# A change to a kernel

A Trainium2 kernel in Tile. Each change is traced through the code before it is run; then its result is given, and at the end why.

## The inputs

From the reference program:

~~~python
D_MODEL = 1024
BATCH = 1
SEQ = 1024
DEPTH = 1
N_MIXERS = 2
EPS = 1e-6
GDN_QK_HEADS = 8
GDN_V_HEADS = 16
GDN_HEAD_DIM = 128
GDN_CONV = 4
GDN_CHUNK = 64
GDN_QK_W = GDN_QK_HEADS * GDN_HEAD_DIM
GDN_V_W = GDN_V_HEADS * GDN_HEAD_DIM
GDN_CONV_W = 2 * GDN_QK_W + GDN_V_W
GDN_IN = GDN_CONV_W + GDN_V_W + 2 * GDN_V_HEADS
NSA_HEADS = 16
NSA_GROUPS = 4
NSA_HPG = NSA_HEADS // NSA_GROUPS
NSA_HEAD_DIM = 64
NSA_CMP_LEN = 32
NSA_CMP_STRIDE = 16
NSA_SLC_LEN = 64
NSA_TOP_K = 8
NSA_WINDOW = 512
NSA_QBLOCK = 128
NSA_Q_W = NSA_HEADS * NSA_HEAD_DIM
NSA_KV_W = NSA_GROUPS * NSA_HEAD_DIM
NSA_IN = 2 * NSA_Q_W + 6 * NSA_KV_W + 3 * NSA_HEADS
REL_BUCKETS = 32
REL_MAX_DIST = 128
NEG_INF = -1e30
N_HEADS_A = 4
HEAD_DIM_A = 64
W_A = N_HEADS_A * 2 * HEAD_DIM_A
N_HEADS_B = 4
HEAD_DIM_B = D_MODEL // 8
W_B = N_HEADS_B * HEAD_DIM_B
CONV_W = 4
Q_BLOCK = 128
MLSTM_CHUNK = 64
N_IN = 4 * W_A + 5 * W_B + 2 * N_HEADS_B + 2 * D_MODEL
_drawn_inputs = setup_inputs
def setup_inputs(seed=0):
    out = dict(first_inputs(seed))
    for name, value in second_inputs(seed + 1).items():
        if name != "x":
            out[name + "_2"] = value
    return out
def setup_inputs(seed=0):
    import zlib
    import numpy as np
    out = dict(_drawn_inputs(seed))
    spreads = {}
    factors = {'ada_b': 3.06}
    for name, (base, spread) in spreads.items():
        noise = np.random.default_rng([zlib.crc32(name.encode()), seed]).standard_normal(out[name].shape)
        drawn = base * np.exp(spread * noise) if base else spread * noise
        out[name] = jnp.asarray(drawn.astype(out[name].dtype))
    for name, factor in factors.items():
        out[name] = (out[name] * factor).astype(out[name].dtype)
    return out
~~~

## The kernel

This version passes the check below. Parts that the changes do not touch are left out, as marked.

~~~python
from collections import deque
from contextlib import ExitStack
import concourse.bass as bass
import concourse.tile as tile
from concourse import mybir
F32 = mybir.dt.float32
F32R = mybir.dt.float32r
AF = mybir.ActivationFunctionType
OP = mybir.AluOpType
PSUM = bass.MemoryType.PSUM
DRAM = bass.MemoryType.DRAM
T = 1024
# ... lines 13 to 24 left out
class Pace:
    ENGINES = ("tensor", "vector", "scalar", "gpsimd", "sync")
    def __init__(self):
        self.t = dict.fromkeys(self.ENGINES, 0.0)
        self.dma = 0.0
        self.slots, self.seen, self.count = {}, {}, {}
        self.table = self.group = None
# ... lines 32 to 49 left out
    def ready(self, eng, boxes, write):
        r = 0.0
        for tile_, p0, p1, f0, f1 in boxes:
            for a in tile_:
                if a[0] < p1 and p0 < a[1] and a[2] < f1 and f0 < a[3]:
                    t = max(a[4], a[5]) if write else a[4]
                    if a[6] != eng:
                        r = max(r, t + self.latency(a[6], eng))
                    elif eng != "tensor":
                        r = max(r, a[4] + SELF.get(eng, 0.0))
        return r
    def there(self, ap, write=True):
        return self.ready(None, [self.box(ap)], write)
    def latency(self, src, dst):
        return 0.27 if dst == "tensor" else 0.2 if src == "tensor" else 0.14
    def note(self, eng, boxes, t, write):
        for tile_, p0, p1, f0, f1 in boxes:
            if write:
                tile_[:] = [a for a in tile_ if not (p0 <= a[0] and a[1] <= p1 and f0 <= a[2] and a[3] <= f1)]
                tile_.append([p0, p1, f0, f1, t, 0.0, eng])
                continue
            for a in tile_:
                if a[:4] == [p0, p1, f0, f1] and a[6] == eng:
                    a[5] = max(a[5], t)
                    break
            else:
                tile_.append([p0, p1, f0, f1, 0.0, t, eng])
    def cost(self, eng, op, outs, ins, args):
        n = 1
        for _, c in outs[0].ap[1:]:
            n *= c
        k = n / 1000
        if eng == "tensor":
            if op == "transpose":
                return 0.85 * k
# ... lines 85 to 91 stand in the diff
            return max(0.42 * k, 0.84e-3 * m) if ins[0].dtype == F32R else max(1.68 * k, 1.68e-3 * m)
        if eng == "vector":
            return 0.07 + 1.04 * k + (0.06 if op == "scalar_tensor_tensor" else 0)
        if eng == "scalar":
            f = args.get("func", None)
            load = 0.0
            if f is not None and f not in (AF.Copy, AF.Square, AF.Identity):
                g = AF.Exp if f == AF.Exp else f
                load = 0.0 if g == self.table else 1.28
                self.table = g
            return load + (0.15 if len(ins) > 1 else 0.08) + 0.83 * k + (0.09 if len(outs) > 1 else 0)
        if op == "memset":
            return 0.05 + 0.83 * k
        return 0.6 + 1.7 * k if op == "tensor_scalar" else 0.15 + 2.1 * k
    def plan(self, eng, args, kw):
        aps = [a for a in (*args, *kw.values()) if isinstance(a, bass.AP)]
        outs = [kw["out"] if "out" in kw else aps[0]]
        ins = [a for a in aps if a is not outs[0]]
        if kw.get("accum_out") is not None:
            outs.append(kw["accum_out"])
            ins = [a for a in ins if a is not outs[1]]
        box = lambda x: [b for b in map(self.box, x) if b]
        bo, bi = box(outs), box(ins)
        psum = box([a for a in ins if bass.MemoryType.PSUM in str(a.space)])
        return outs, ins, bo, bi, max(self.ready(eng, bo + psum, True), self.ready(eng, bi, False))
    def issue(self, eng, op, args, kw, plan):
        outs, ins, bo, bi, ready = plan
        start = max(self.t[eng], ready)
        if op == "dma_start":
            n = 4
            for _, c in outs[0].ap:
# ... lines 123 to 125 left out
            end = self.dma + 1.0
        else:
            f = dict(func=args[2]) if op == "activation" else {}
            end = self.t[eng] = start + self.cost(eng, op, outs, ins, f)
        src = "dma" if op == "dma_start" else eng
        self.note(src, bo, end, True)
        self.note(src, bi, end, False)
        return start, end
class Engine:
    def __init__(self, net, name, eng):
        self.net, self.name, self.eng = net, name, eng
    def __getattr__(self, op):
        f = getattr(self.eng, op)
        def run(*args, **kw):
            net, pace = self.net, self.net.pace
            plan = pace.plan(None if self.name == "sync" else self.name, args, kw)
            if net.auto:
                start = max(plan[-1], pace.t[self.name]) if BUSY else plan[-1]
                slack = SLACK[self.name] + (net.es if self.name != "tensor" else 0)
                while start > pace.t["tensor"] + slack and net.fill():
                    pass
                if start > pace.t["tensor"] + slack:
                    if self.name == "tensor":
                        pace.t["tensor"] = start
                    net.defer()
            r = f(*args, **kw)
            x = pace.issue(self.name, op, args, kw, plan)
            if PROBE is not None:
                PROBE[r.ins.name] = (self.name, op, *x, plan[-1])
            return r
        return run
# ... lines 157 to 165 stand in the diff
SLK = (1.0, 0.4, 0.5, 0.0)
class Paced:
    def __init__(self, net, nc):
        self.nc = nc
        for e in Pace.ENGINES:
            setattr(self, e, Engine(net, e, getattr(nc, e)))
    def __getattr__(self, name):
        return getattr(self.nc, name)
class Work:
    def __init__(self, net, slack):
        self.q, self.net, self.slack = deque(), net, slack
    def extend(self, items):
        for f, eng, *cond in items:
            if not isinstance(eng, str):
                nm = f.__code__.co_names
                eng = "vector" if "vector" in nm else "scalar" if "scalar" in nm else "gpsimd" if "gpsimd" in nm else "vector"
            self.q.append((f, eng, *cond, *[None] * (2 - len(cond))))
    def due(self, force):
        f, eng, after, stage = self.q[0]
        if stage and stage not in self.net.past:
            return False
        pace = self.net.pace
        t = pace.t["tensor"]
        if force:
            return True
        if pace.t[eng] > t + self.slack:
            return False
        ap = after and after()
        return ap is None or pace.there(ap) <= (max(t, pace.t[eng]) if self is self.net.hot else t)
    def run(self, force=False):
        n = 0
        while self.q and self.due(force):
            self.q.popleft()[0]()
            n += 1
            if force:
                break
        return n
    def flush(self):
        while self.q:
            self.q.popleft()[0]()
class Net:
    def __init__(self, ctx, tc, ins, out):
        self.ctx, self.tc = ctx, tc
        self.pace, self.auto, self.slack = Pace(), False, 0.0
        self.nc = Paced(self, tc.nc)
        self.i, self.out = ins, out
        pool = lambda **kw: ctx.enter_context(tc.tile_pool(**kw))
        self.cp = pool(name="consts", bufs=1)
        self.hp = pool(name="acts", bufs=16)
        self.wp = pool(name="weights", bufs=3)
        self.dp = pool(name="scratch", bufs=1, space=DRAM)
        self.pp = pool(name="pproj", bufs=2, space=PSUM)
        self.gp = pool(name="psmall", bufs=2, space=PSUM)
        self.gs = pool(name="pscan", bufs=2, space=PSUM)
        self.queue = deque()
        self.cur = self.parked = None
        self.hot, self.cold, self.side, self.lazy = (Work(self, x) for x in SLK)
        self.order = [self.cold, self.hot, self.side, self.lazy]
# ... lines 224 to 229 stand in the diff
    def pss(self, name):
        return self.gs.tile([128, 512], F32, name=name, tag="s")
    def act_slot(self, name):
        return self.hp.tile([128, 1024], F32R, name=name, tag="H")
    def big(self, tag):
        return self.sp.tile([128, 1024], F32, name=tag, tag=tag, bufs=2)
    def const(self, shape, name, dt=F32):
        return self.cp.tile(shape, dt, name=name)
    def split_lo(self, lo, full, hi, eng=None):
        if eng is None:
            t = self.pace.t
            eng = self.nc.gpsimd if t["gpsimd"] + self.pen < max(t["vector"], t["tensor"]) else self.nc.vector
        eng.tensor_tensor(lo, full, hi.bitcast(F32), OP.subtract)
    def step(self):
        auto, self.auto = self.auto, False
        self.n += 1
        t = self.pace.t["tensor"]
        if self.cur is None and self.queue:
            self.cur = self.queue.popleft()
        for job in (self.parked, self.cur):
            if job is None:
                continue
            try:
                if (next(job.gen) == "blocked" and job is self.cur and self.parked is None and self.queue
                        and ("scan", 0) not in self.past):
                    self.parked, self.cur = job, None
            except StopIteration:
                job.done = True
                if job is self.cur:
                    self.cur = None
# ... lines 260 to 262 left out
        if not n and t == self.pace.t["tensor"]:
            for w in self.order[:3]:
                if w.run(True):
# ... lines 266 to 269 left out
    def defer(self):
        auto, self.auto = self.auto, False
        n = sum(w.run() for w in self.order)
# ... lines 273 to 285 left out
    def wait(self, job):
        n = self.n
        while not job.ready:
# ... lines 289 to 291 left out
    def drain(self, work):
        while work.q:
            self.step()
        return ()
    def need(self, job):
        while not job.done:
# ... lines 298 to 312 left out
    def whi(self, i):
        if i < len(self.wseq) and not {"hi", "pair"} & self.wseq[i].keys():
# ... lines 315 to 317 left out
            if s["m"] == 32:
                s["pair"] = t[:, :64 * s["n"]].rearrange("p (k x c) -> p k x c", x=2, c=32)
                self.nc.scalar.copy(s["pair"][:, :, 0], s["raw"])
                return
            s["hi"] = t[:, :s["n"] * s["m"]]
            self.nc.scalar.copy(s["hi"], s["raw"].rearrange("p k c -> p (k c)"))
    def wlo(self, i):
        if i < len(self.wseq) and "lo" not in self.wseq[i]:
            self.whi(i)
            s = self.wseq[i]
            if s["m"] == 32:
                s["lo"] = s["pair"][:, :, 1]
                self.split_lo(s["lo"], s["raw"], s["pair"][:, :, 0])
                return
            s["lo"] = self.wp.tile([128, 512], F32R, name="wlo", tag="wlo")[:, :s["n"] * s["m"]]
            self.split_lo(s["lo"], s["raw"].rearrange("p k c -> p (k c)"), s["hi"])
    def wget(self, spec):
# ... lines 335 to 343 left out
        v = [spec[x].rearrange("p (k c) -> p k c", c=spec["m"]) for x in ("hi", "lo")]
# ... lines 345 to 353 left out
    def product(self, w, col0, m, stride, acts, evac, halves=(0, 1), hook=None, after=None,
# ... lines 355 to 358 left out
        def gen():
# ... lines 360 to 363 left out
            for n, (k, h) in enumerate(order):
# ... lines 365 to 367 left out
                while len(a) <= k or a[k][h] is None or not self.there(a[k][h][1], False):
# ... lines 369 to 376 left out
            while after and after not in self.past:
# ... lines 378 to 381 left out
    def hold(self, job):
        while len(self.held) > 1 and not self.held[0].ready:
            yield
        self.held = [*self.held[-1:], job]
    def narrow(self, w, col0, stride, acts, evac, pairs, psum=None, weights=None):
        job = Job()
        specs = [] if weights else [self.wspec(w, q * 128, col0, 32, 4, stride) for q in (0, 4)]
        def gen():
# ... lines 390 to 396 left out
            for k, h in pairs:
# ... lines 398 to 401 left out
                while len(a) <= k or a[k][h] is None or not self.there(a[k][h][1], False):
# ... lines 403 to 415 left out
    def together(self, *jobs):
        todo = list(jobs)
        while todo:
# ... lines 419 to 429 left out
    def consts(self):
# ... lines 431 to 433 left out
        def rows(key, *parts):
            t = self.sp.tile([128, 128], F32, name=key, tag="softplus", bufs=4)
            n = 0
            for name, ap in parts:
                m = ap.shape[0]
                nc.sync.dma_start(t[n:n + m, :], ap)
                self.col[name] = (key, n, m)
                n += m
            self.rows[key] = t, n
# ... lines 443 to 470 left out
        self.ada_t = self.sp.tile([128, 6, 256], F32, name="ada_t", tag="U", bufs=1)
# ... lines 472 to 481 left out
    def columns(self, *keys):
        for key in keys:
            src, m = self.rows[key]
            p = self.ps()
            self.nc.tensor.transpose(p[:, :m], src[:m], self.ident[:m, :m])
            self.nc.vector.tensor_copy(getattr(self, key)[:, :m], p[:, :m])
    def p(self, name, k=None):
        key, n, m = self.col[name]
        t = getattr(self, key)
# ... lines 491 to 497 left out
    def modulated(self):
        nc, i = self.nc, self.i
        tiles = {}
# ... lines 501 to 529 left out
        def normed(half):
# ... lines 531 to 538 left out
            nc.scalar.activation(std[:, s], rstat[:, s], AF.Sqrt, bias=self.eps, scale=1.0 / D)
            nc.vector.reciprocal(rr[:, s], std[:, s])
            for c in (slice(0, 256), slice(256, 1024)):
                for t in ts:
# ... lines 543 to 545 left out
                    else:
                        nc.scalar.activation(x, x, AF.Copy, scale=rr[:, t:t + 1])
        def ada(g):
# ... lines 549 to 555 left out
            nc.scalar.copy(row, p[:, :256])
# ... lines 557 to 565 left out
        def hidden(k, half):
            if half == 0:
                self.hid_t[k] = self.act_slot("hid_hi"), self.act_slot("hid_lo")
            hi, lo = self.hid_t[k]
            s = slice(half * 512, half * 512 + 512)
            p = self.ps()
            for t in range(4):
                nc.tensor.transpose(p[:, t * 128:(t + 1) * 128], self.xs[half * 4 + t][:, k * 128:(k + 1) * 128],
                                    self.ident)
            self.split_scaled(hi[:, s], lo[:, s], p, sc[:, k:k + 1], self.mod[:, k:k + 1], True)
            self.hid[k][half] = hi[:, s], lo[:, s]
        self.hid_t = {}
        normed(0)
        ada(0)
        pair = self.sp.tile([128, KD, 2, 32], F32R, name="ba_w", tag="Vl", bufs=1)
        ba = ba.rearrange("p (k c) -> p k c", c=32)
        nc.scalar.copy(pair[:, :, 0], ba)
        self.split_lo(pair[:, :, 1], ba, pair[:, :, 0])
        self.ba_w = [pair[:, k].rearrange("p x c -> p (x c)") for k in range(KD)]
        self.wlo(0)
        self.auto = True
        for k in range(2):
            hidden(k, 0)
        normed(1)
        for k in range(2):
            hidden(k, 1)
            yield
        for g in range(1, 4):
            ada(g)
            if g == 2:
                self.columns("convw", "par")
            for k in (2 * g, 2 * g + 1):
                hidden(k, 0)
                hidden(k, 1)
# ... lines 600 to 605 stand in the diff
        def product(ct, k0):
            if k0 == 0:
                sums[ct] = self.sp.tile([128, 128], F32, name="adga", tag="adgs", bufs=4)
            for k in range(4):
                c = cond[:, k0 + k:k0 + k + 1]
                if k0 + k:
# ... lines 612 to 617 stand in the diff
                nc.tensor.matmul(p[:, q:q + 1], sums[c0 + q], self.ones[:, 0:1], start=True, stop=True)
            m = slice(16 + c0, 20 + c0)
            nc.vector.tensor_tensor(self.mod[:, m], p[:, :4], self.p("ada_b")[:, m], OP.add)
        def item(f, *a):
            return lambda: f(*a)
        for ct in range(KD):
            for k0 in (0, 4):
                self.lazy.extend([(item(load, ct, k0), "sync", lambda: w.get(0), ("scan", 0)),
                                  (item(product, ct, k0), "vector", lambda: w[0])])
            if ct % 4 == 3:
                self.lazy.extend([(item(add, ct - 3), "tensor", item(sums.get, ct))])
        self.gated = self.dp.tile([8, 128], F32, name="gated")
        def rows():
            p = self.ps()
            nc.tensor.transpose(p[:8, :128], self.mod[:, 16:24], self.ident)
            t = self.sp.tile([8, 128], F32, name="gateT", tag="adgs", bufs=4)
            nc.vector.tensor_copy(t, p[:8, :128])
            nc.sync.dma_start(self.gated, t)
        self.lazy.extend([(rows, "tensor")])
    def split_scaled(self, hi, lo, p, scale, shift, dve):
        nc, t = self.nc, self.pace.t
        v = self.sp.tile([128, 512], F32, name="spl", tag="ktok", bufs=2)
        if t["scalar"] < t["vector"] or not dve:
            nc.scalar.activation(v, p, AF.Identity, bias=shift, scale=scale)
        else:
            nc.vector.tensor_scalar(v, p, scale, shift, op0=OP.mult, op1=OP.add)
        nc.scalar.copy(hi, v)
        self.split_lo(lo, v, hi, None if dve else nc.gpsimd)
    def gates(self, job):
        nc, i = self.nc, self.i
        ba = job.out
# ... lines 649 to 656 left out
        nc.scalar.activation(self.beta, pv[:, :, 0:16], AF.Exp, scale=-1.0)
# ... lines 658 to 708 left out
    def delta_consts(self):
        nc = self.nc
        self.V = self.sp.tile([128, 16, 128], F32, name="Vinv", bufs=1)
        self.VT = self.sp.tile([128, 16, 64], F32, name="VTinv", bufs=1)
        nc.gpsimd.memset(self.V, 0.0)
        nc.gpsimd.memset(self.VT, 0.0)
        self.odram = [self.dp.tile([128, 1024], F32, name=f"odram{h}") for h in range(HV)]
        self.G = {}
    def conv_items(self, dst, ps, wcol):
# ... lines 718 to 723 left out
        return ([(lambda: nc.scalar.activation(dst, ps, AF.Copy, scale=wcol(3)), 0.9)]
                + [(tap(t, a, a + 512), 0.6) for t in (2, 1, 0) for a in (0, 512)]
                + [(lambda: nc.scalar.activation(dst, dst, AF.Silu), 0.6)])
    def chan(self, col0, ct, alloc, after, pairs=None):
# ... lines 728 to 740 left out
    def job_z(self, h, pairs=None):
# ... lines 742 to 745 left out
        def hook(k):
            if h == HV - 1:
                self.oload(0, k - 1, OB)
# ... lines 749 to 751 left out
    def prep_e(self, j):
        nc = self.nc
        S = self.G[j] = {}
# ... lines 755 to 764 left out
    def prep_k(self, j, job):
        nc, sp = self.nc, self.sp
        S = self.G[j]
# ... lines 768 to 776 left out
        U = sp.tile([128, 2, 8, 128], F32, name="U", tag="U", bufs=1)
# ... lines 778 to 782 left out
        for q in range(2):
            p = self.pss("kk")
# ... lines 785 to 787 left out
            for a in range(2):
                s = slice(4 * q, 4 * q + 4)
                f = lambda t: t.rearrange("p n c -> p (n c)")
                nc.vector.tensor_tensor(f(U[:, a, s]), p, f(E[a][:, s]), OP.mult)
# ... lines 792 to 797 left out
        for a in range(2):
            nc.vector.tensor_tensor(b2[:, a], self.beta[:, :, 2 * j + a], rk2, OP.mult)
            nc.gpsimd.tensor_tensor(U[:, a], U[:, a], b2[:, a][:, :, None].to_broadcast([128, 8, 128]), OP.mult)
            nc.vector.tensor_tensor(b2d[:, a], b2[:, a], self.dl[:, :, 2 * j + a], OP.mult)
        yield 1
        S["U"] = U.rearrange("p a n c -> p (a n) c")
# ... lines 804 to 806 left out
    def k_norm(self, j):
        S = self.G[j]
# ... lines 809 to 839 left out
    def blocks(self, j):
        nc, sp = self.nc, self.sp
        U = self.G[j]["U"]
# ... lines 843 to 851 left out
        def put():
            for b in range(4):
                s = slice(32 * b, 32 * b + 32)
                nc.sync.dma_start(ud[16 * b:16 * b + 16].rearrange("u s c -> s u c"), U[s, :, s])
# ... lines 856 to 871 left out
        def get():
            for b, c0 in ((0, 0), (2, 0), (1, 32)):
                nc.sync.dma_start(self.VT[32 * b:32 * b + 32, :, c0:c0 + 32],
                                  vtd[16 * b:16 * b + 16].rearrange("u s c -> s u c"))
            for b in (1, 3, 0, 2):
                s = slice(32 * b, 32 * b + 32)
                nc.sync.dma_start(self.V[s, :, s], vd[16 * b:16 * b + 16].rearrange("u s c -> s u c"))
        self.cold.extend([(put, "sync", lambda: U)] + [(load(t), "sync", lambda: ud) for t in half])
        self.cold.extend((row(r), "vector", lambda: Ul) for r in range(31))
        self.cold.extend([(out, "vector"), (get, "sync", lambda: vtd, ("scan", j - 1) if j else None)])
    def levels(self, j):
        nc, sp, S = self.nc, self.sp, self.G[j]
        V, U = self.V, S["U"]
        VT = self.VT.rearrange("q u (g p i) -> q u g i p", p=2, i=16)
        yield from self.drain(self.cold)
        G = sp.tile([128, 16, 32], F32, name="G", tag="Vl", bufs=1)
        p = self.ps("pG").rearrange("p (u c) -> p u c", c=32)
        half = [(slice(64 * q, 64 * q + 32), slice(64 * q + 32, 64 * q + 64)) for q in range(2)]
        for q, (e, o) in enumerate(half):
            for u in range(16):
                nc.tensor.matmul(p[o, u, :], U[e, u, o], VT[e, u, 0], start=True, stop=True)
        nc.scalar.copy(G[half[0][1]], p[half[0][1]])
        nc.vector.tensor_copy(G[half[1][1]], p[half[1][1]])
        yield 2
        p = self.ps("pV").rearrange("p (u c) -> p u c", c=32)
        for q, (e, o) in enumerate(half):
            for u in range(16):
                nc.tensor.matmul(p[e, u, :], G[o, u, :], V[o, u, o], start=True, stop=True)
        for e, o in half:
            nc.scalar.activation(V[e, :, o], p[e], AF.Copy, scale=-1.0)
        p = self.ps("pVT").rearrange("p (u c) -> p u c", c=32)
        o = slice(32, 64)
        for u in range(16):
            nc.tensor.matmul(p[o, u, :], V[o, u, o], G[o, u, :], start=True, stop=True)
        nc.vector.tensor_scalar(VT[o, :, 0], p[o].rearrange("q u (i p) -> q u i p", p=2), -1.0, None, op0=OP.mult)
# ... lines 907 to 929 stand in the diff
        heads = (2 * j, 2 * j + 1)
        sl = [slice(a * 128, (a + 1) * 128) for a in range(2)]
        ssy = S["ssy"] = sp.tile([128, 8, 2], F32, name="ssy", tag="st_ssy")
        junk = sp.tile([128, 128], F32, name="junk", tag="junk", bufs=1)
        def squares(n):
            for a in range(2):
                nc.scalar.activation(junk, S["v"][n // 4][:, n % 4, a * 128:(a + 1) * 128], AF.Square,
                                     accum_out=ssy[:, n, a:a + 1])
        st = None
        for n in range(NCH):
            ch = slice(n * 128, (n + 1) * 128)
            v = S["v"][n // 4][:, n % 4]
            if n:
                pk = self.pss("pks")
                nc.tensor.matmul(pk[:, :256], S["kT"][:, ch], st, start=True, stop=True)
                nc.tensor.matmul(pk[:, 256:], S["qT"][:, ch], st, start=True, stop=True)
                x = sp.tile([128, 256], F32, name="xv", tag="xv")
                for a in range(2):
                    nc.vector.scalar_tensor_tensor(x[:, sl[a]], pk[:, sl[a]], self.negc[:, n, heads[a]:heads[a] + 1],
                                                   v[:, sl[a]], op0=OP.mult, op1=OP.add)
                qs = sp.tile([128, 256], F32, name="qs", tag="qs")
                for a in range(2):
                    nc.scalar.activation(qs[:, sl[a]], pk[:, 256 + a * 128:384 + a * 128], AF.Copy,
                                         scale=self.egc[:, n, heads[a]:heads[a] + 1])
                yield fill
            else:
                x = v
            pt = self.pss("ptx")
            for a in range(2):
                nc.tensor.matmul(pt[:, sl[a]], self.V[:, a * 8 + n, :], x[:, sl[a]], start=True, stop=True)
            if n + 1 < NCH:
                wd = sp.tile([128, 256], F32, name="wd", tag="wd")
                for a in range(2):
                    nc.scalar.activation(wd[:, sl[a]], pt[:, sl[a]], AF.Copy, scale=S["b2d"][:, a, n:n + 1])
            w = sp.tile([128, 256], F32, name="w", tag="wv")
            for a in range(2):
                nc.scalar.activation(w[:, sl[a]], pt[:, sl[a]], AF.Copy, scale=S["b2"][:, a, n:n + 1])
# ... lines 967 to 969 left out
            if n + 1 < NCH:
                pS = self.pss("pst")
# ... lines 972 to 981 left out
            po = self.pss("po")
# ... lines 983 to 990 left out
    def finish(self, j, zjobs):
# ... lines 992 to 1009 left out
        for a in range(2):
            z = zjobs[a].out
            for q in range(2):
# ... lines 1013 to 1017 left out
                if j == HQ - 1 and q == 0:
                    h = 2 * j + a
                    self.oraw[0, h] = zq
                    for k in range(h + 1):
                        self.osplit(0, k)
                yield 1
            def put(h=2 * j + a, z=z):
                nc.sync.dma_start(self.odram[h], z)
                self.past.add(("out", h))
            self.cold.extend([(put, "sync", lambda z=z: z)])
        del self.G[j]
    def work(self, name):
        return self.tc.tile_pool(name=name, bufs=2, reuse_waits="tile")
    def block1(self):
        self.consts()
        self.delta_consts()
        pairs = [(k, h) for g in range(0, KD, 2) for h in range(2) for k in (g, g + 1)]
        def ev(ps, job):
            job.out = self.big("vT")
            def out(h):
                return lambda: self.nc.scalar.copy(job.out[:64, 512 * h:512 * h + 512], ps[h][:64])
            return [(out(h), "scalar") for h in range(2)]
        ba = self.narrow(self.i["gdn_w_in"], 6144, 6176, lambda: self.hid, ev,
                         pairs, lambda: [self.pss("ba") for _ in range(2)], lambda k: self.ba_w[k])
        K, Q, V, Z = {}, {}, {}, {}
        K[0], Z[0] = self.job_k(0, pairs), [self.job_z(0, pairs), self.job_z(1)]
        V[0], Q[0], K[1] = [self.job_v(0), self.job_v(1)], self.job_q(0), self.job_k(1)
        self.wseq[:4] = [self.wseq[x] for x in (0, 2, 1, 3)]
        for n, ahead in enumerate(AH):
            self.wseq[n].update(idx=n, ahead=ahead)
        both = Job()
        both.gen = self.together(ba, K[0], Z[0][0])
        jobs = [both, Z[0][1], *V[0], Q[0], K[1]]
# ... lines 1051 to 1057 stand in the diff
                    elif x == "z":
                        Z[j + 1].append(self.job_z(2 * j + 2 + len(Z[j + 1])))
                        jobs.append(Z[j + 1][-1])
                    elif x == "q":
                        Q[j + 1] = self.job_q(j + 1)
                        jobs.append(Q[j + 1])
                    elif x == "k" and j < HQ - 2:
                        K[j + 2] = self.job_k(j + 2)
                        jobs.append(K[j + 2])
        self.out_jobs()
        self.block2_jobs()
        self.queue.extend((*jobs, self.out_a))
        yield from self.modulated()
        yield from self.wait(ba)
        self.hot.slack, self.es = GHS, GES
        yield from self.gates(ba)
        self.hot.slack, self.es = SLK[0], 0.0
        yield from self.prep_k(0, K[0])
        self.k_norm(0)
        self.prep_e(1)
        yield from self.prep_v(0, V[0])
        self.past.add(("v", 0))
        yield from self.prep_q(0, Q[0])
        yield from self.levels(0)
        self.order = [self.hot, self.cold, self.side, self.lazy]
        yield from self.prep_k(1, K[1])
        for j in range(HQ):
            yield from self.scan(j, 2)
            self.past.add(("scan", j))
            yield from self.finish(j, Z[j])
            self.past.add(("finish", j))
            if j + 2 < HQ:
                self.prep_e(j + 2)
            elif j + 1 < HQ:
                self.lazy.flush()
            if j + 1 < HQ:
                yield from self.prep_v(j + 1, V[j + 1])
                self.past.add(("v", j + 1))
                yield from self.levels(j + 1)
                if j + 2 < HQ:
                    yield from self.prep_k(j + 2, K[j + 2])
                yield from self.prep_q(j + 1, Q[j + 1])
        yield from self.drain(self.cold)
    def bcast(self, src, width, name, pool, **kw):
        t = pool.tile([128, width], F32, name=name, **kw)
        self.nc.sync.dma_start(t, ap_of(src, 0, [[0, 128], [1, width]]))
        return t
    def rsqrt_mean(self, ss, n, name):
        nc = self.nc
        r = self.sp.tile(list(ss.shape), F32, name=name, tag=name)
# ... lines 1108 to 1121 stand in the diff
            self.osp[r, h] = (t[:, :512], t[:, 512:])
    def there(self, ap, write=True):
        return self.pace.there(ap, write) <= self.pace.t["tensor"] + 0.3
    def osplit_there(self, r, h):
        if (r, h) not in self.osp and (r, h) in self.oraw and self.there(self.oraw[r, h], False):
            self.osplit(r, h)
# ... lines 1128 to 1134 stand in the diff
                for h in hs}
        ps = {}
        self.pdram = [self.dp.tile([128, 1024], F32, name=f"pdram{c}") for c in range(2)]
        def psum(r, g):
            t = [self.pp.tile([128, 1024], F32, name="yps", tag="pp") for _ in range(2)]
            ps[r, g] = [t[c // 2][:, (c % 2) * 512:(c % 2) * 512 + 512] for c in range(4)]
        def evac(r, g, c):
            for e in (c - 1, c):
                y = self.yT[r, g, e] = self.sp.tile([128, 512], F32, name="yT", tag="yT", bufs=6)
                self.nc.vector.tensor_tensor(y, ps[r, g][e], self.gate[:, g * 512:(g + 1) * 512], OP.mult)
        def store(r, g, c):
            t = self.big("vT")
            for e in (c - 1, c):
                self.nc.scalar.copy(t[:, (e % 2) * 512:(e % 2) * 512 + 512], ps[r, g][e])
            self.nc.sync.dma_start(self.pdram[c // 2], t)
        def product(r, g, h, cs, start, end, last=None):
            w = [spec[r, g, h][x] for x in ("hi", "lo")]
            while not self.osplit_there(r, h):
                yield "later"
            for c in cs:
                while start and not self.there(ps[r, g][c]):
                    yield "later"
                m = slice(c * 128, c * 128 + 128)
                self.mm3(ps[r, g][c], [o[:, m] for o in self.osp[r, h]], w, start, end is not None)
                if end and c % 2:
                    end(r, g, c)
                if last and c == cs[-1]:
                    last()
                yield
        def rounds(r, g, hs, ahead, start=True, end=evac):
            part = lambda h, cs, last=None: product(r, g, h, cs, start and h == hs[0], end if h == hs[-1] else None, last)
            for h in hs:
                s = spec[r, g, h]
                while not self.osplit_there(r, h):
                    self.oload(r, h, 5 if r else OB)
# ... lines 1170 to 1188 left out
        def split0(h):
            for d in (1, 2, 3):
                self.osplit_there(0, h + d)
                if (0, h + d) not in self.osp:
                    self.oload(0, h + d, OB)
        def split1(h):
            for d in range(2, 5):
                self.oload(1, h + d)
            self.osplit(1, h + 1)
            self.osplit(1, h + 2)
# ... lines 1199 to 1201 left out
        def gen_a():
            while not all(j.ready for j in self.held):
# ... lines 1204 to 1209 left out
        def gen_b():
            for h in range(5):
                self.oload(1, h)
            yield from rounds(0, 1, rest, lambda h: self.osplit(1, h - HV + 2), start=False)
            psum(0, 0)
            yield from rounds(0, 0, rest, lambda h: self.osplit(1, h - HV + 4))
# ... lines 1216 to 1222 left out
    def h2split(self, k, r):
        v = self.hv[k, r]
        t = self.act_slot("h2hl")
        self.nc.scalar.copy(t[:, :512], v)
        self.split_lo(t[:, 512:], v, t[:, :512])
        self.h2[k][r] = (t[:, :512], t[:, 512:])
    def out_phase(self):
        sp = self.sp
        self.hot.slack, self.es = OHS, OES
        self.pen = OPEN
# ... lines 1233 to 1243 left out
    def norm_tokens(self, r):
# ... lines 1245 to 1258 left out
        for n, g in enumerate((0, 1) if r else (1, 0)):
            s = slice(g * 512, (g + 1) * 512)
            for q in range(4):
                while (r, g, q) not in self.yT:
# ... lines 1263 to 1267 left out
                nc.gpsimd.tensor_tensor(xg, xg, self.yT[r, g, q], OP.add)
# ... lines 1269 to 1283 left out
        for q in range(4):
            nc.vector.tensor_scalar(x[q], x[q], r1[:, q:q + 1], None, op0=OP.mult)
            h.append(sp.tile([128, 1024], F32, name="h2", tag="h2", bufs=4))
            if q % 2:
                nc.scalar.activation(h[q], x[q], AF.Copy, scale=r2[:, q:q + 1])
# ... lines 1289 to 1304 left out
    def t4(self, name, tag, bufs=2):
# ... lines 1306 to 1320 left out
    def qk_items(self, kind, t, ps, s):
        nc = self.nc
        rows = slice(0, 64), slice(64, 128)
        def high(c, d):
            return lambda: nc.scalar.copy(t[c][d, s], ps[rows[c], s]), "scalar"
# ... lines 1326 to 1332 left out
    def block2_jobs(self):
        nc, i = self.nc, self.i
        def plain(col0, tag, bufs, kind, m=128, after=None):
# ... lines 1336 to 1342 left out
        def first(col0, half, kind, store):
            def evac(ps, job):
# ... lines 1345 to 1351 left out
                f = AF.Silu if kind == "z" else AF.Copy
# ... lines 1353 to 1367 left out
        def sums(ps, job):
            job.out = self.t4("prob", "prob", 4)[:8]
            def add(q, h):
# ... lines 1371 to 1373 left out
                return lambda: nc.scalar.copy(d, p), "scalar"
# ... lines 1375 to 1378 left out
        for h in range(1, 4):
            o = h * 128
            self.ajobs.append([qk(o, "q", h), qk(512 + o, "k", h),
                               plain(1024 + o, "xT", 2, AF.Copy), plain(1536 + o, "zT", 2, AF.Silu)])
        self.mjobs = []
        for h in range(4):
            o = h * 128
            self.mjobs.append([convd(2560 + o, "kT", 4 + h, h), plain(3072 + o, "xT", 2, AF.Copy, after=("mv", h - 1) if h else None),
# ... lines 1387 to 1418 left out
    def merge_split(self, k):
        nc = self.nc
        def hi():
            self.macts[k] = (self.act_slot("mhi"), self.act_slot("mlo"))
            nc.scalar.copy(self.macts[k][0], self.merged[k])
        def lo():
# ... lines 1425 to 1428 left out
        return [(hi, 0.5), (lo, 0.7)]
# ... lines 1430 to 1451 left out
    def attention(self, h):
# ... lines 1453 to 1460 left out
        yield from self.token_major(vT, lambda q, p: nc.scalar.copy(
# ... lines 1462 to 1469 left out
        def scores(i, c):
            S = 128 * (i + 1)
# ... lines 1472 to 1475 left out
            for n, a in enumerate(range(0, S, 512)):
                b = min(S, a + 512)
                sc = self.pss("sc")
# ... lines 1479 to 1486 left out
            nc.scalar.activation(t, t, AF.Exp, bias=mx[:, n:n + 1], scale=0.125, accum_out=sums[:, c, i:i + 1])
# ... lines 1488 to 1492 left out
        def transposes(i):
            pT = pTs[i] = sp.tile([128, 8, 128], F32, name="pT", tag="pT")
            for q in range(0, i + 1, 4):
# ... lines 1496 to 1501 left out
                nc.scalar.copy(dst, p[:, :m * 128])
# ... lines 1503 to 1623 left out
    def mlstm(self, h):
# ... lines 1625 to 1640 left out
        yield from self.token_major(jobs[1].out, lambda q, p: nc.scalar.copy(
# ... lines 1642 to 1646 left out
        yield from self.token_major(jobs[3].out, lambda q, p: nc.scalar.copy(flat(ot, q), p), 1)
# ... lines 1648 to 1652 left out
        def ahead(n):
            ch = slice(n * 128, (n + 1) * 128)
            p = self.pss("kq")
# ... lines 1656 to 1658 left out
            if n + 1 < NCH:
                vw = sp.tile([128, 129], F32, name="vw", tag="vw")
                nc.gpsimd.tensor_scalar(vw, v1[:, n], self.wk[:, n, h:h + 1], None, op0=OP.mult)
                pS = self.pss("kv")
# ... lines 1663 to 1669 left out
        def out(n):
# ... lines 1671 to 1674 left out
            if n:
                pc = self.ps()
                nc.tensor.matmul(pc[:, :129], qT[:, ch], st[n], start=True, stop=True)
                nc.scalar.activation(nm, pc[:, :129], AF.Copy, scale=self.we[:, n, h:h + 1])
# ... lines 1679 to 1699 left out
    def heads(self):
        self.ya, self.yb = [], []
        self.hot.slack, self.es = HHS, HES
        self.pen = HPEN
# ... lines 1704 to 1717 left out
    def merge(self):
# ... lines 1719 to 1721 left out
        for y in self.ya + self.yb:
            hi, lo = (sp.tile([128, 1024], F32R, name=x, tag="ysp", bufs=16) for x in ("yhi", "ylo"))
            nc.scalar.copy(hi, y)
            for c, eng in ((0, nc.vector), (1, nc.gpsimd)):
                s = slice(512 * c, 512 * c + 512)
                self.split_lo(lo[:, s], y[:, s], hi[:, s], eng)
            self.yacts.append([(hi[:, :512], lo[:, :512]), (hi[:, 512:], lo[:, 512:])])
# ... lines 1729 to 1731 left out
    def final(self):
        nc, i, sp = self.nc, self.i, self.sp
        wo, X = {}, {}
        def split(k):
            for c in range(2):
# ... lines 1737 to 1739 left out
                if k == 0:
                    self.wlo(spec["idx"])
                    wo[k, c] = (spec["hi"], spec["lo"])
                    continue
                hi, lo = (sp.tile([128, 512], F32R, name=x_, tag="wo", bufs=28) for x_ in ("wohi", "wolo"))
                raw = spec["raw"][:, 0]
                nc.scalar.copy(hi, raw)
                self.split_lo(lo, raw, hi, nc.vector if c else nc.gpsimd)
                wo[k, c] = (hi, lo)
# ... lines 1749 to 1771 left out
        P = [wide(), wide(), [self.ps(), self.ps()], [self.pss("po"), self.pss("po")]]
# ... lines 1773 to 1794 left out
        for t in range(4, NCH):
            load(t)
            st = new()
            p = wide() if t < 6 else [self.ps(), self.ps()] if t < 7 else [self.pss("po"), self.pss("po")]
# ... lines 1799 to 1804 left out
    def run(self):
        with self.tc.manual_schedule():
            with self.work("delta") as self.sp:
                self.pump(self.block1())
            self.mp = self.ctx.enter_context(self.tc.tile_pool(name="mid", bufs=4, reuse_waits="tile"))
            with self.work("outp") as self.sp:
                self.pump(self.out_phase())
            self.gp0 = self.ctx.enter_context(self.tc.tile_pool(name="gate0", bufs=1, reuse_waits="tile"))
            with self.work("heads") as self.sp:
                self.pump(self.heads())
            with self.work("merge") as self.sp:
                self.pump(self.merge())
            with self.work("final") as self.sp:
                self.final()
# ... lines 1819 to 1821 left out
def build(tc, ins, out):
    with ExitStack() as ctx:
        Net(ctx, tc, ins, out).run()
def kernel(**inputs):
# ... lines 1826 to 1830 left out
    for name in _INS:
        a = np.ascontiguousarray(inputs[name])
        arrays[f"in_{name}"] = a
        ins[name] = nc.dram_tensor(f"in_{name}", a.shape, mybir.dt.from_np(a.dtype), kind="ExternalInput").ap()
# ... lines 1835 to 1839 left out
~~~

## The check

Each version is built for the chip and then run in the instruction-level simulator with its race detector on. The run must end, and the outputs must be finite and agree with the reference within bounds. A version can fail by a data race, a semaphore race, a deadlock, NaN or inf, wrong values, a read of memory that it has not written, or a refusal by the build. The simulator fills memory that was never written with NaN and refuses most reads of bytes that still belong to an earlier tile. Tile gives a tile its slot at its first write; tiles of one tag take their slots in the order in which the code first writes them, while other ready work may be reordered; a deadlock over slots is found when the kernel is built. The race detector takes semaphore waits and drains, with what follows from them, as order. Queue order serves between TensorE's matmuls and transposes, except in the row-tile case below; on another engine it does not order a compute instruction's write after an earlier compute instruction's read, whatever the distance. It also counts as data races, when nothing orders them, two engines on one PSUM bank and 32-partition quadrant, reads included; two matmuls from different row tiles of one tiling mode into one bank and quadrant; and two Pool instructions in which different Q7 cores both read or both write the same 16 partitions, the cores being counted from each operand's start partition. A wait on an engine's compute instruction covers its earlier compute instructions. Most reads of SBUF or PSUM bytes last written under another tensor's name are refused, padding included.

## Change 1, to the kernel above

~~~diff
--- before.py
+++ after.py
@@ -85,7 +85,7 @@
             m = 1
             for _, c in ins[0].ap[1:]:
                 m *= c
-            group = outs[0].ap[0][1] <= 32 and (outs[0].tensor.name, outs[0].ap[0][0])
+            group = outs[0].ap[0][1] <= 64 and (outs[0].tensor.name, outs[0].ap[0][0])
             group, self.group = self.group, group and (group[0], outs[0].offset)
             if group and self.group and group != self.group and group[0] == self.group[0]:
                 return 0.03
@@ -157,9 +157,10 @@
 PROBE = None
 BUSY = 1
 OB = 2
+QUEUE = "vvzqzk"
 AH = 1, 1, 0, 1
-OPEN, HPEN = 0.6, 0.6
-GHS, GES = 3.0, 0.0
+OPEN, HPEN = 0.8, 0.6
+GHS, GES = 3.5, -0.25
 OHS, OES, HHS, HES = 3.0, -1.0, 3.0, -1.5
 SLACK = dict(tensor=0.0, vector=3.0, scalar=3.0, gpsimd=3.0, sync=3.0)
 SELF = dict(vector=0.12, scalar=0.03, gpsimd=0.1)
@@ -224,6 +225,7 @@
         self.n, self.past, self.held = 0, set(), []
         self.wseq, self.wn = [], 0
         self.es = 0.0
+        self.osp, self.oraw, self.lent = {}, {}, False
         self.pen = 0.6
     def ps(self, name="g"):
         return self.gp.tile([128, 512], F32, name=name, tag="g")
@@ -600,6 +602,9 @@
                 yield
         w, sums = {}, {}
         def load(ct, k0):
+            for key in self.unsplit()[:1 - OB]:
+                self.osplit(*key)
+            self.lent = True
             w[0] = self.sp.tile([128, 4, 128], F32, name="adag", tag="oraw", bufs=OB)
             nc.sync.dma_start(w[0], ap_of(i["ada_w"], k0 * 128 * 3072 + 2048 + ct * 128,
                                           [[3072, 128], [128 * 3072, 4], [1, 128]]))
@@ -612,6 +617,7 @@
                     nc.vector.scalar_tensor_tensor(sums[ct], w[0][:, k], c, sums[ct], op0=OP.mult, op1=OP.add)
                 else:
                     nc.vector.tensor_scalar(sums[ct], w[0][:, k], c, None, op0=OP.mult)
+            self.lent = False
         def add(c0):
             p = self.ps()
             for q in range(4):
@@ -907,23 +913,24 @@
         yield 2
         G2 = sp.tile([128, 16, 64], F32, name="G2", tag="Ul", bufs=1)
         lo, hi = slice(0, 64), slice(64, 128)
-        for q in range(2):
-            p = self.ps("pG2").rearrange("p (u c) -> p u c", c=64)
+        def g2(p, u):
+            nc.tensor.matmul(p[hi, u % 8, :], U[lo, u, hi], VT[lo, u], start=True, stop=True)
+        def v2(p, u):
+            nc.tensor.matmul(p[lo, u % 8, :], G2[hi, u, :], V[hi, u, hi], start=True, stop=True)
+        for q in range(3):
+            p = (self.pss if q == 2 else self.ps)("pV2").rearrange("p (u c) -> p u c", c=64)
             for u in range(8):
-                nc.tensor.matmul(p[hi, u, :], U[lo, 8 * q + u, hi], VT[lo, 8 * q + u], start=True, stop=True)
-            if q:
-                nc.vector.tensor_copy(G2[hi, 8 * q:8 * q + 8], p[hi])
+                if q < 2:
+                    g2(p, 8 * q + u)
+                if q:
+                    v2(p, 8 * q + u - 8)
+            if q == 0:
+                nc.scalar.copy(G2[hi, :8], p[hi])
+            elif q == 1:
+                nc.vector.tensor_copy(G2[hi, 8:], p[hi])
+                nc.scalar.activation(V[lo, :8, hi], p[lo], AF.Copy, scale=-1.0)
             else:
-                nc.scalar.copy(G2[hi, 8 * q:8 * q + 8], p[hi])
-            yield 1
-        for q in range(2):
-            p = self.pss("pV2").rearrange("p (u c) -> p u c", c=64)
-            for u in range(8):
-                nc.tensor.matmul(p[lo, u, :], G2[hi, 8 * q + u, :], V[hi, 8 * q + u, hi], start=True, stop=True)
-            if q:
-                nc.vector.tensor_scalar(V[lo, 8 * q:8 * q + 8, hi], p[lo], -1.0, None, op0=OP.mult)
-            else:
-                nc.scalar.activation(V[lo, 8 * q:8 * q + 8, hi], p[lo], AF.Copy, scale=-1.0)
+                nc.vector.tensor_scalar(V[lo, 8:, hi], p[lo], -1.0, None, op0=OP.mult)
             yield 1
     def scan(self, j, fill):
         nc, sp, S = self.nc, self.sp, self.G[j]
@@ -1051,7 +1058,7 @@
         for j in range(HQ):
             if j < HQ - 1:
                 V[j + 1], Z[j + 1] = [], []
-                for x in "vvzqzk":
+                for x in QUEUE:
                     if x == "v":
                         V[j + 1].append(self.job_v(2 * j + 2 + len(V[j + 1])))
                         jobs.append(V[j + 1][-1])
@@ -1108,14 +1115,23 @@
         nc.scalar.activation(r, ss, AF.Sqrt, bias=self.eps, scale=1.0 / n)
         nc.vector.reciprocal(r, r)
         return r
+    def unsplit(self):
+        return [x for x in self.oraw if x not in self.osp]
     def oload(self, r, h, bufs=5):
         if 0 <= h < HV and (r, h) not in self.oraw and ("out", h) in self.past:
+            if len(self.unsplit()) + self.lent >= bufs:
+                return
             t = self.sp.tile([128, 512], F32, name="oraw", tag="oraw", bufs=bufs)
             self.nc.sync.dma_start(t, self.odram[h][:, r * 512:(r + 1) * 512])
             self.oraw[r, h] = t
     def osplit(self, r, h):
         if h < HV and (r, h) not in self.osp:
-            self.oload(r, h, 5 if r else OB)
+            while (r, h) not in self.oraw:
+                if self.unsplit():
+                    self.osplit(*self.unsplit()[0])
+                elif self.lent:
+                    self.lazy.run(True)
+                self.oload(r, h, 5 if r else OB)
             t = self.act_slot("ohl")
             self.nc.scalar.copy(t[:, :512], self.oraw[r, h])
             self.split_lo(t[:, 512:], self.oraw[r, h], t[:, :512])
@@ -1128,7 +1144,7 @@
         return (r, h) in self.osp
     def out_jobs(self):
         w = self.i["gdn_w_out"]
-        self.osp, self.oraw, self.yT = {}, {}, {}
+        self.yT = {}
         most, rest, every = range(HV - 2), range(HV - 2, HV), range(HV)
         spec = {(r, g, h): self.wspec(w, h * 128, g * 512, 512, 1, 1024)
                 for r, g, hs in ((0, 0, most), (0, 1, most), (0, 1, rest), (0, 0, rest), (1, 0, every), (1, 1, every))
~~~

### Trace

1. The hunks, in order.
- `cost`: the threshold for `group` goes from 32 to 64 partitions. It touches the `Pace` estimate only.
- Constants: `QUEUE` is named, and `OPEN`, `GHS`, `GES` change. They steer emission order and the engine choice in `split_lo`.
- `Net.__init__`: `osp`, `oraw`, `lent` are created here.
- `load`: splits pending raw tiles and sets `lent` before taking a slot of tag `oraw` (`bufs=OB`, 2).
- `product`: clears `lent`.
- `levels`: the `pG2` and `pV2` loops merge into three trips. PSUM tags `g`, `g`, `s`; SBUF `G2`, `V`, `VT`, `U`.
- `block1`: `QUEUE` replaces the literal string.
- `unsplit`, `oload`, `osplit`: slot accounting for tag `oraw`.
- `out_jobs`: no longer resets `osp` and `oraw`.

2. The merged loop, run by hand. Each `p` is `[128, 512]` fp32, one 2 KiB bank, viewed as 8 × 64 columns.
- q=0: tag `g`. `g2(p, 0..7)` writes `p[hi, 0..7]`. Then `nc.scalar.copy(G2[hi, :8], p[hi])`.
- q=1: tag `g`, one tile. For u=0: `g2(p, 8)` writes `p[hi, 0]` and `v2(p, 0)` writes `p[lo, 0]`. For u=3: `g2(p, 11)`, `v2(p, 3)`. For u=7: `g2(p, 15)`, `v2(p, 7)`.
- q=2: tag `s`. `v2(p, 8..15)` writes `p[lo, 0..7]`. Then `tensor_scalar(V[lo, 8:, hi], p[lo], -1.0, ...)`.
Is `G2` written before each read? `v2` at q=1 reads `G2[hi, 0..7]`, written at q=0. At q=2 it reads `G2[hi, 8..15]`, written by `nc.vector.tensor_copy(G2[hi, 8:], p[hi])` at q=1. All 16 indices of `G2` and of `V[lo, :, hi]` are covered once, as before.

3. Do the two matmul families at q=1 meet in one bank and quadrant from different row tiles? `g2` takes `U[lo, ...]` and `VT[lo, ...]`, starting at SBUF partition 0, and writes PSUM partitions 64..127. `v2` takes `G2[hi, ...]` and `V[hi, ...]`, starting at partition 64, and writes partitions 0..63. The Trainium skill, "TensorE: Matmul & The Clock Gate", states that the row position follows the operands' start partition and the column position follows the output's start partition. So `g2` sits at tile (0, 64) and `v2` at (64, 0), both with K=64 and M=64: different row tiles, one tiling mode, one bank. Their quadrants are 2 and 3 for `g2`, 0 and 1 for `v2`. The check counts such a pair only for one bank and quadrant, and these sets are disjoint. The Trainium skill, "PSUM — Partial Sum Buffer", quotes a vendor sentence that different row tiles cannot share a bank at once, while its measured error is for one bank × quadrant. The check's wording is the quadrant one. The unchanged lines `nc.tensor.matmul(p[o, u, :], U[e, u, o], VT[e, u, 0], ...)` put row tiles 0 and 64 into quadrants 1 and 3 of `pG`, which agrees with that reading. The disjoint slices `p[hi]` and `p[lo]` close the question.

4. Do the written-bits interfere? Every matmul has `start=True, stop=True` and nothing accumulates. The Trainium skill, "PSUM — Partial Sum Buffer", states that a first matmul clears bits and leaves data, over the quadrants it writes. Earlier columns keep their values, and `p[hi]` and `p[lo]` are each written over all 512 columns before a read.

5. The two readers at q=1. VectorE reads `p[hi]` (quadrants 2, 3) and ScalarE reads `p[lo]` (quadrants 0, 1). The last `v2(p, 7)` writes quadrants 0 and 1 while the VectorE copy needs only `g2(p, 15)`: again different quadrants. The ScalarE write to `V[lo, :8, hi]` lands on partitions 0..63, and `v2` reads `V[hi, u, hi]` on 64..127, so no bytes overlap. Output and input partitions match in each copy, both engines may read PSUM, and all types are fp32.

6. Reuse of banks across trips. q=2 writes `p[lo]` of a fresh `s` tile, and q=0 writes `p[hi]` of a fresh `g` tile. A new tile takes its slot after the release of the earlier one, which depends on that tile's readers on ScalarE or VectorE. A wait on such a reader follows the matmuls it read. At q=1 the first write waits for the release likewise. Each tile is consumed before `yield 1`, so in the order of emission no `g` or `s` slot is held across a step of this loop itself. The loop uses three tiles where four stood.

7. `load` with OB=2: `self.unsplit()[:1 - OB]` is `[:-1]`. With one unsplit tile nothing is split, and `adag` takes the second slot. With two, the older is split and one stays. The `adag` shape is 4 × 128 × 4 = 2048 bytes, equal to `[128, 512]` fp32. `lent` is set at `load` and cleared at the end of `product`, which follows it directly in `self.lazy`. The last lazy items are flushed by `self.lazy.flush()` at j = HQ − 2, so `lent` is False from then on. `oload(0, k - 1, OB)` in `hook` runs only for `h == HV - 1`.

8. Can `oload` now skip a load that a later line needs? It returns when `len(self.unsplit()) + self.lent >= bufs`. In `hook`, with heads 0 and 1 loaded and unsplit, 2 >= 2 and further loads are skipped. `split0` and `rounds` call `oload` again on later trips: `while not self.osplit_there(r, h): self.oload(...)`. For h=2 the earlier heads are split, since round h needs them, so a refusal requires two unsplit later heads, or one while `lent` is set. `split0` loads in order h+1, h+2, h+3, so the wanted head is among the loaded ones. The rest of `rounds` is left out.

9. The entry `self.oraw[0, h] = zq` in `finish` counts as unsplit without holding a slot. It is followed by `for k in range(h + 1): self.osplit(0, k)`. Take h=14 with k=5 not loaded: `unsplit()` is non-empty, so its first key is split by the recursive call, which skips the loop because the key is in `oraw`. Then `oload` is retried. The list shrinks each pass, reaching (0, 14) itself if needed, and the load goes through once the count is below 2. Splitting `zq` earlier in the same loop reads the same finished data.

10. Can the `while` in `osplit` spin? Only if `("out", h)` is not in `past`. The old line then failed on `self.oraw[r, h]`, so the old order had it present. `put` sits in `self.cold`, and the heads up to 13 are drained by `yield from self.drain(self.cold)` in `levels(7)` before `finish(7)`. Heads 14 and 15 come from `zq` for r=0, and `block1` ends with a drain before r=1 starts.

11. r=1 with `bufs=5`: `gen_b` loads heads 0..4, count 5. `split1` loads h+2..h+4, refused at 5 unsplit, and `osplit(1, h + 1)` loads on demand. The guard lowers the number of live raw tiles. The order of `ohl` tiles in tag `H` (16 slots) stays ascending in h, apart from the `zq` case, where at most 16 tiles for r=0 are live as before.

12. The reset removed from `out_jobs`: both dicts are empty at that point, because `out_jobs` runs before `modulated`. The pacing constants move where background items are emitted and which engine runs `split_lo`, whose operands are in SBUF. Data order comes from Tile's tracked accesses. Whether the new emission order closes a slot cycle in `H` or the weight tags depends on lines left out.

13. Weighing. No printed line gives a certain fault. The riskiest new access is the q=1 bank shared by `g2` and `v2` from row tiles 0 and 64, closed by the outputs `p[hi, u % 8, :]` and `p[lo, u % 8, :]`, which lie in disjoint quadrants. Next is a slot deadlock from the changed pacing, which the `oload` guard works against. The forecast is a pass.

Verdict before the run: it passes the check (chance of passing: 77 in 100).

### Result

The version passed the check.

## Why change 1 passed

A near version deadlocked:

~~~text
DeadlockException: Deadlock detected!
Tile oraw_8284 (needed by I-8285, InstDMACopy from kernel.py::151) is waiting for a slot of tag 'oraw' (without tag= or offset=, a tile's tag is its name) of pool 'delta' (bufs=2); all of that tag's slots are held by oraw_8246, oraw_8265.
If the tiles on a line above must be live at the same time, raise bufs= for their tag or give some of them another tag.
  line 1837, in kernel: with tile.TileContext(nc) as tc:
~~~

From that version to this one (the hunks that bear on the fault; 2 others are left out):

~~~diff
--- before.py
+++ after.py
@@ -158,7 +158,8 @@
 BUSY = 1
 OB = 2
+QUEUE = "vvzqzk"
 AH = 1, 1, 0, 1
-OPEN, HPEN = 0.6, 0.6
-GHS, GES = 3.0, 0.0
+OPEN, HPEN = 0.8, 0.6
+GHS, GES = 3.5, -0.25
 OHS, OES, HHS, HES = 3.0, -1.0, 3.0, -1.5
 SLACK = dict(tensor=0.0, vector=3.0, scalar=3.0, gpsimd=3.0, sync=3.0)
@@ -225,4 +226,5 @@
         self.wseq, self.wn = [], 0
         self.es = 0.0
+        self.osp, self.oraw, self.lent = {}, {}, False
         self.pen = 0.6
     def ps(self, name="g"):
@@ -601,4 +603,7 @@
         w, sums = {}, {}
         def load(ct, k0):
+            for key in self.unsplit()[:1 - OB]:
+                self.osplit(*key)
+            self.lent = True
             w[0] = self.sp.tile([128, 4, 128], F32, name="adag", tag="oraw", bufs=OB)
             nc.sync.dma_start(w[0], ap_of(i["ada_w"], k0 * 128 * 3072 + 2048 + ct * 128,
@@ -613,4 +618,5 @@
                 else:
                     nc.vector.tensor_scalar(sums[ct], w[0][:, k], c, None, op0=OP.mult)
+            self.lent = False
         def add(c0):
             p = self.ps()
@@ -1110,6 +1116,10 @@
         nc.vector.reciprocal(r, r)
         return r
+    def unsplit(self):
+        return [x for x in self.oraw if x not in self.osp]
     def oload(self, r, h, bufs=5):
         if 0 <= h < HV and (r, h) not in self.oraw and ("out", h) in self.past:
+            if len(self.unsplit()) + self.lent >= bufs:
+                return
             t = self.sp.tile([128, 512], F32, name="oraw", tag="oraw", bufs=bufs)
             self.nc.sync.dma_start(t, self.odram[h][:, r * 512:(r + 1) * 512])
@@ -1117,5 +1127,10 @@
     def osplit(self, r, h):
         if h < HV and (r, h) not in self.osp:
-            self.oload(r, h, 5 if r else OB)
+            while (r, h) not in self.oraw:
+                if self.unsplit():
+                    self.osplit(*self.unsplit()[0])
+                elif self.lent:
+                    self.lazy.run(True)
+                self.oload(r, h, 5 if r else OB)
             t = self.act_slot("ohl")
             self.nc.scalar.copy(t[:, :512], self.oraw[r, h])
~~~

The weakest place is tag `oraw` in pool `delta`, which has two slots (`OB = 2`). A raw tile keeps its slot until its readers in `osplit` are done: `self.nc.scalar.copy(t[:, :512], self.oraw[r, h])` and the `split_lo` after it.

The near version took a tile in `oload` with no count. Its message states the rule: `oraw_8284`, written by a DMA, waits for a slot while `oraw_8246` and `oraw_8265` hold both. All three carry the name `oraw`, so they come from `oload`, not from `load`, whose tile is `adag`. The heads are not named. Likely `hook` or `split0` issued a third load while two tiles were unsplit, and their splits stood behind work that could not pass the stalled load.

The line that prevents this is `if len(self.unsplit()) + self.lent >= bufs: return`: with 2 unsplit and `bufs` 2, no third tile is taken. The loop `while (r, h) not in self.oraw:` splits the oldest tile first, so a demanded load follows the reads that free its slot. `lent` counts `adag` in the same sum, and `[:1 - OB]` splits down to one unsplit tile before `adag` is taken; no run shows them needed.

The kernel before the change has the same unguarded `oload` and passed; likely only its emission order protected it. The pacing constants differ too, so the guard without them is not run.

The trace in hindsight. Step 8 decided it: the guard refuses a third `oraw` tile at 2 >= 2. Step 13 ranked that slot deadlock second, behind the shared bank; the near version failed there. Step 13 tied it to the changed pacing, but the near version deadlocked with the old `OPEN`, `GHS` and `GES`, so those constants are not needed for the fault. Step 6's phrase "no `g` or `s` slot is held across a step" holds, in the order of emission, only for the loop's own yields: each tile's readers are issued before `yield 1`, and its slot is released when they finish, but `net.fill()` in `Engine.run` may emit other work before those readers. Steps 8 to 12 rested in part on left-out lines of `rounds`, `finish` and the weight tags. The pass settles step 12's slot cycle and step 3's race count for the check; two row tiles sharing one bank on the chip is not run, and the PSUM page's vendor sentence forbids it.

To carry over. When a change shifts emission order in a kernel whose prefetch loads share a tag with few slots, count at each `tile()` call the tiles of that tag whose readers are not yet issued, other names on the tag included, and find the line that keeps the count below `bufs`.
